# A change to a kernel

A Trainium2 kernel in raw Bass. Each change is traced through the code before it is run; then its result is given, and at the end why.

## The inputs

From the reference program:

~~~python
D_MODEL = 2048
BATCH = 1
SEQ = 256
DEPTH = 4
GRID_W = 64
CTX_LEN = 256
N_MIXERS = 3
EPS = 1e-6
F_GROUPS = 4
M_HEADS = 8
M_DQK = D_MODEL // (2 * M_HEADS)
M_DV = D_MODEL // M_HEADS
M_QK = M_HEADS * M_DQK
M_V = M_HEADS * M_DV
M_CHUNK = 64
M_IN = 2 * M_QK + 3 * M_V + 4 * M_HEADS
A_HEADS = 16
A_KV = 4
A_HD = 128
A_GROUP = A_HEADS // A_KV
A_Q = A_HEADS * A_HD
A_KVW = A_KV * A_HD
A_IN = 2 * A_Q + 2 * A_KVW
A_BLOCK = 128
A_ROT_AXIS = A_HD // 2
ROPE_THETA = 10000.0
N_FNET = (DEPTH + 2) // 3
N_MLSTM = (DEPTH + 1) // 3
N_ATTN = DEPTH // 3
DEPTH_2 = 1
N_HEADS = 16
HEAD_DIM = 64
N_KV = 4
HEADS_PER_KV = N_HEADS // N_KV
ATTN_WIDTH = N_HEADS * HEAD_DIM
KV_WIDTH = N_KV * HEAD_DIM
N_NSA_BRANCHES = 3
CMP_BLOCK = 32
CMP_STRIDE = 16
CMP_HIDDEN = 4 * HEAD_DIM
SEL_BLOCK = 64
N_SEL = 16
N_FORCED_LOCAL = 2
WINDOW = 512
Q_CHUNK = 32
FORCE_BONUS = 1e4
NEG_INF = -1e30
ROPE_THETA_2 = 500000.0
ROPE_DIM = HEAD_DIM // 4
HEAD_OUT_WIDTH = D_MODEL // N_HEADS
def setup_inputs(seed=0):
    out = dict(first_inputs(seed))
    for name, value in second_inputs(seed + 1).items():
        if name != "x":
            out[name + "_2"] = value
    return out
def setup_inputs(seed=0):
    import zlib
    import numpy as np
    out = dict(_drawn_inputs(seed))
    spreads = {}
    factors = {'norm_g': 3.314,
     'mlstm_hn': 8.0,
     'attn_qn': 8.0,
     'attn_kn': 8.0,
     'q_norm_g_2': 8.0,
     'k_norm_cmp_g_2': 8.0,
     'k_norm_slc_g_2': 8.0,
     'k_norm_swa_g_2': 8.0,
     'cmp_pos_emb_k_2': 8.0,
     'cmp_pos_emb_v_2': 6.128,
     'b_router_group_2': 8.0,
     'b_router_expert_2': 5.835}
    for name, (base, spread) in spreads.items():
        noise = np.random.default_rng([zlib.crc32(name.encode()), seed]).standard_normal(out[name].shape)
        drawn = base * np.exp(spread * noise) if base else spread * noise
        out[name] = __import__('jax').numpy.asarray(drawn.astype(out[name].dtype))
    for name, factor in factors.items():
        out[name] = (out[name] * factor).astype(out[name].dtype)
    return out
~~~

## The kernel

This version passes the check below. Parts that the changes do not touch are left out, as marked.

~~~python
import itertools
import numpy as np
import concourse.bass as bass
from concourse import mybir
from contextlib import ExitStack
F32 = mybir.dt.float32
I32 = mybir.dt.int32
F32R = mybir.dt.float32r
BF16 = mybir.dt.bfloat16
ALU = mybir.AluOpType
ACT = mybir.ActivationFunctionType
AX = mybir.AxisListType.X
EPS = 1e-6
NB = 16
TWO_PI_A = 6.28125
# ... lines 16 to 22 stand in the diff
NADA = 256
NG0 = 4
GP = 8
GC = GP // 4
class Sig:
# ... lines 28 to 32 left out
    def up(self, sig, *names):
        sig.n += sig.step
        for name in names:
            self.now.setdefault(name, []).append((sig.sem, sig.n))
        return sig.sem, sig.step
    def at(self, *names):
        return [t for name in names for t in self.known[name]] if self.known else []
# ... lines 40 to 46 left out
        self.engine, self.seen = engine, {}
    def wait_ge(self, *tokens):
        for group in tokens:
            for sem, value in group:
                if value > self.seen.get(id(sem), 0):
                    self.seen[id(sem)] = value
                    self.engine.wait_ge(sem, value)
# ... lines 54 to 58 left out
def program(nc, I, out):
    with ExitStack() as stack:
        _program(nc, I, out, stack)
def _program(nc, I, out, stack):
    def sb(name, shape, dt=F32):
        return stack.enter_context(nc.sbuf_tensor(name, shape, dt))
    def sig(name, step=1):
        return Sig(stack.enter_context(nc.semaphore(name)), step)
    XD = nc.dram_tensor("xd", (NB, 128, 512), F32, kind="Internal").ap()
    XT = nc.dram_tensor("xtok", (256, 2048), F32, kind="Internal").ap()
    with ExitStack() as layers:
        HT, YT, WR, WH, WL, SCB = (layers.enter_context(nc.sbuf_tensor(name, shape, dt)) for name, shape, dt in (
            ("HT", [128, 2, NB, 512], F32R), ("YT", [128, NB, 512], F32), ("WR", [128, R, 1024], F32),
            ("WH", [128, NP, 1024], F32R), ("WL", [128, NP, 1024], F32R), ("SCB", [128, 2, 2048], F32)))
    HH_, HL_ = HT[:, 0], HT[:, 1]
    E_XS = sb("E_XS", [128, 2, NB, 512])
    E_RING = sb("E_RING", [128, 8192])
    E_DYN = sb("E_DYN", [128, 8192])
# ... lines 77 to 83 stand in the diff
    IDN = sb("IDN", [128, 128])
    ONE = sb("ONE", [128, 128])
    EPSC = sb("EPSC", [128, 1])
    SML = sb("SML", [128, 640])
    MSK = sb("MSK", [128, 1])
    NMSK = sb("NMSK", [128, 1])
    EPSS = sb("EPSS", [128, 1])
    EPSQ = sb("EPSQ", [128, 1])
    M_CS = sb("M_CS", [128, 552], F32R)
    RT = sb("RT", [128, 4])
    psum = [stack.enter_context(nc.psum_tensor(f"PS{i}", [128, 512], F32)) for i in range(8)]
    mm_done, hi_done, act_done = sig("mm_done"), sig("hi_done"), sig("act_done")
    lo_done = sig("lo_done")
    dve_done, ada_done, pool_done = sig("dve_done"), sig("ada_done"), sig("pool_done")
# ... lines 98 to 103 left out
    const_landed = {n: sig(f"const_{n}_landed", 16) for n in (
        "ident", "first", "gains", "c2", "ct0", "ct3", "mlstm", "attn", "masks", "pos", "nsa_c", "who", "w2", "kc",
        "vc", "ks", "kw", "r_w", "moe")}
# ... lines 107 to 110 left out
    L = Ledger()
    place = {}
    plan = {"src": [], "split": [], "raw": {}, "slots": [], "slot": [], "before": {}, "held": {}, "first": {},
            "slot4": {}, "ada": [], "sp": [], "moe": {}, "ring": None, "done": False, "ready": False}
    SQR = [AR[:, NAR - 512 * (i + 1):NAR - 512 * i] for i in range(2)]
    MOR = [AR[:, NAR - 1024 + 256 * i:NAR - 768 + 256 * i] for i in range(4)]
    RS = AR[:, NAR - 1536:NAR - 1024]
# ... lines 118 to 122 left out
    def carver(end=NAR - 1536):
        at = [0]
        def carve(size, shape=None, **kw):
            at[0] += size
            assert at[0] <= end, at
            ap = AR[:, at[0] - size:at[0]]
            return ap.rearrange(shape, **kw) if shape else ap
        return carve
    cv = carver()
    F_Z = [*(cv(512) for _ in range(4)), *(AR[:, NAR - 1536 + 512 * i:NAR - 1024 + 512 * i] for i in range(2))]
    F_TMP = [cv(512) for _ in range(2)]
    F_SD = [cv(516, "p (c s n) -> p c s n", c=2, s=2) for _ in range(2)]
    F_Q = [cv(258, "p (s n) -> p s n", s=2) for _ in range(2)]
# ... lines 136 to 146 stand in the diff
    M_ACOL = SML[:, 0:160].rearrange("p (t r) -> p t r", t=4)
    M_ECOL = SML[:, 160:320].rearrange("p (t r) -> p t r", t=4)
# ... lines 149 to 154 stand in the diff
    A_KT = cv(2048, "p (g n) -> p g n", g=4)
    A_PM = [cv(1024, "p (t n) -> p t n", t=2) for _ in range(2)]
    A_PT = [cv(1024, "p (s n) -> p s n", s=4) for _ in range(2)]
    A_QT = [YT[:, 12 + 2 * i:14 + 2 * i, 0:256] for i in range(2)]
    A_RAW = A_PM[1].rearrange("p t n -> p (t n)")
# ... lines 160 to 174 left out
    cv = carver(NAR)
    N_QB = cv(2048, "p (n t) -> p n t", n=8)
    N_KD = [cv(1024, "p (g t) -> p g t", g=4) for _ in range(2)]
    N_VV = cv(1024, "p (t n) -> p t n", t=2)
    N_QN = [cv(512) for _ in range(2)]
    N_SQ = cv(60)
    N_PM = cv(1024)
    N_CMP = cv(480, "p (t n) -> p t n", t=2)
    N_CST = cv(276)
    N_CC = [cv(60, "p (g n) -> p g n", g=4) for _ in range(2)]
    N_TC = cv(64, "p (c t n) -> p c t n", c=2, t=2)
    N_PW = [cv(272) for _ in range(3)]
    N_OT = cv(256)
    N_WHO = cv(1024, "p (n e) -> p n e", n=8)
    N_PT = WR[:, 4, :].rearrange("p (a n) -> p a n", a=4)
    N_KR = [N_PT[:, 2 * i:2 * i + 2, :] for i in range(2)]
    N_PS = [[N_PM[:, 0:256].rearrange("p (r n) -> p r n", r=2), N_PM[:, 512:1024].rearrange("p (r n) -> p r n", r=2)],
# ... lines 192 to 199 left out
    N_ST = [SML[:, 432 + 16 * i:448 + 16 * i] for i in range(8)]
# ... lines 201 to 224 left out
    E_RW = AR[:, 8192:8512]
# ... lines 226 to 236 left out
    E_S = AR[:, 8512:10240]
# ... lines 238 to 245 left out
    E_IN = AR[:, 8192:10240].rearrange("p (b n) -> p b n", b=8)
# ... lines 247 to 249 left out
    E_ROUND = [flat.rearrange("p (j n) -> p j n", n=512) for flat in (AR[:, 0:8192], E_RING[:])] + [E_XS[:, 0]]
# ... lines 251 to 260 left out
    def tile_of(u, j):
        return landing(u, slice(j, j + 1)).rearrange("p j a n -> p (j a) n" if u == 2 else "p j n -> p (j n)")
# ... lines 263 to 274 left out
        at = 256 * (1 - half) + 32 * (j % 8)
# ... lines 276 to 317 left out
    S2Q = AR[:, 8204:8718]
    S2 = S2Q[:, 2:514].rearrange("p (k n) -> p k n", n=32)[:, :, 0:2]
    SEL = SML[:, 64:68]
    ADAP = [*(AR[:, 1024 * i:1024 * i + 1024] for i in range(6)), WR[:, 3, :], WR[:, 4, :]]
    ADAW = [WR[:, 3, :], WR[:, 4, :]]
    ADAL = [AR[:, 4620:5644], AR[:, 5644:6668], AR[:, 7180:8204]]
# ... lines 324 to 326 left out
        at = sum(map(len, LATER.values()))
# ... lines 328 to 334 left out
    def rows_of(c):
        return (AR[:, 7180:7692] if c < N1 else AR[:, 0:512] if late_rows(c) else SQR[0])[:, 0:32 * GP]
# ... lines 337 to 360 left out
    def tensor_program(e):
# ... lines 362 to 393 left out
        def three(ps, job, wh, wl, c, cols, last=15):
# ... lines 395 to 432 left out
        def high(tag, c, tb=None):
# ... lines 434 to 436 left out
        def first_piece(tag, c0, banks, weight, block, ready, last):
            for c in (c0, c0 + 1):
                for m, ps in enumerate(banks):
                    w.wait_ge(L.at(*ready(c, m)))
                    for part in (0, 1):
                        e.matmul(ps, *weight(part, c - c0, m, block(HH_, c, m)), start=c == 0 and part == 0, stop=False)
            for c in (c0, c0 + 1):
                w.wait_ge(L.at(("h", tag, c)))
                for m, ps in enumerate(banks):
                    i = e.matmul(ps, *weight(0, c - c0, m, block(HL_, c, m)), start=False, stop=c == last)
            return i
        def kproject(tag, jobs, sources, cols, ready="h", between=()):
# ... lines 449 to 451 left out
            def columns(q, s, ms):
# ... lines 453 to 455 left out
                for m in ms:
                    if q == 0:
                        banks.append(acc(jobs[m]))
                    n = slice(128 * m, 128 * m + 128)
# ... lines 460 to 636 left out
        def across(j):
            lg = [place[("lg", tb)] if j else bank(4 + tb, ("lg", tb)) for tb in range(2)]
            w.wait_ge(L.at(("x", "nsa", j), "r_wg"))
            for tb in range(2):
                t = slice(256 + 128 * tb, 384 + 128 * tb)
# ... lines 642 to 645 left out
        def turn_x(j, tx):
            for tb in range(2):
                t = slice(256 + 128 * tb, 384 + 128 * tb)
# ... lines 649 to 682 left out
        def halved(ps, s, tag, g, tb, ks):
            wh, wl = (part_of(W, s).rearrange("p (k n) -> p k n", n=256) for W in (WH, WL))
            w.wait_ge(L.at(("lo", s)))
            t = slice(128 * tb, 128 * tb + 128)
            for k in ks:
# ... lines 688 to 693 left out
        def first_gates():
# ... lines 695 to 706 left out
            def chunk(c, then={}):
# ... lines 708 to 710 left out
                for k, ps in enumerate(gates):
                    b = slice(128 * k, 128 * k + 128)
# ... lines 713 to 841 left out
        def mlstm():
# ... lines 843 to 847 left out
            def vo(h):
                tproject(("vo", h), I["m_vo"][h], 1, ALL, acc if h else wrk)
            def z_(h, b):
                hproject(("z", 2 * h + b), I["m_z"][2 * h + b], 1)
            vo(0)
# ... lines 853 to 860 left out
            for h in range(8):
# ... lines 862 to 865 left out
                for d in range(2):
                    ps = bank(4 + d, ("cb", h, d))
                    row = 32 * d + h
                    w.wait_ge(L.at("m_c"))
                    e.matmul(ps[:], M_ONE[:, row:row + 1].to_broadcast([104, 128]), M_C, start=True,
                             stop=True).then_inc(*L.up(mm_done, ("full", ("cb", h, d))))
                for k in range(4):
                    c0 = 0 if k < 2 else 256
                    ps = bank(6 + k % 2, ("S", h, k))
                    w.wait_ge(L.at(("qe", h), ("ke", h)))
                    e.matmul(ps[:, 0:512 - c0], qk[:, 1, 128 * k:128 * k + 128], qk[:, 0, c0:512], start=True,
                             stop=True).then_inc(*L.up(mm_done, ("full", ("S", h, k)), ("qk_used", h)))
# ... lines 878 to 883 left out
                    elif k == 3 and h < 7:
                        k_(h + 1)
                for tb in range(4):
                    for d in range(2):
                        ps = bank(4 + (2 * tb + d) % 4, ("pv", h, tb, d))
# ... lines 889 to 897 stand in the diff
                else:
                    z_(h, 1)
                for b in range(2):
                    ps = bank(6 + b, ("mt", h, b))
                    for tb in range(4):
# ... lines 903 to 906 left out
        def attn():
# ... lines 908 to 937 left out
            def values(h):
                g = slice(128 * (h // 4), 128 * (h // 4) + 128)
                ps = wrk(("ao", h))
                w.wait_ge(L.at(("pt", h), ("av", "e")))
                for tb in range(2):
                    t = slice(128 * tb, 128 * tb + 128)
# ... lines 944 to 977 left out
                def at():
                    turn_keys(g)
                    turn_keys(g + 1)
# ... lines 981 to 987 left out
        def nsa():
# ... lines 989 to 1059 left out
            def pool_out(n):
# ... lines 1061 to 1069 left out
                for k in range(2):
                    w.wait_ge(L.at(("pl", 2 * g + k)))
# ... lines 1072 to 1170 left out
        def moe():
# ... lines 1172 to 1190 left out
            def late(half):
                ps = bank(7, ("e_late", half))
                w.wait_ge(L.at("e_late"))
                for b in range(4 * half, 4 * half + 4):
                    s = slice(128 * b, 128 * b + 128)
# ... lines 1196 to 1323 left out
    def scalar_program(e):
# ... lines 1325 to 1337 left out
        def cut_to(n):
            while cut[0] < min(n, len(plan["split"])):
# ... lines 1340 to 1344 left out
                e.activation(part_of(WH, s), place_of(plan["slot"][p])[:, 0:width(s)], ACT.Copy, scale=1.0).then_inc(
# ... lines 1346 to 1386 left out
        def split_norm(tag, before):
            def high(j, part):
                shifted(tag, j, part, ALL, [("full", ("out", before, 15, part))])
            def last_square(part, ready):
                w.wait_ge(L.at(("sum", before, 13), ready))
                t = slice(256 * part, 256 * part + 256)
# ... lines 1393 to 1414 left out
        def first_norm():
# ... lines 1416 to 1421 left out
            for u in range(8):
# ... lines 1423 to 1428 left out
                for j in (2 * u, 2 * u + 1):
                    if j == 1:
                        w.wait_ge(L.at(("full", ("rs", "x0")), ("mo", 0, 1)))
                        e.activation(RS, place[("rs", "x0")][:], ACT.Copy, scale=1.0).then_inc(
# ... lines 1433 to 1462 left out
        def split_y(tag, n, cols, free):
            a, b = cols
            w.wait_ge(L.at(("y", tag, n)), L.at(*free))
            e.activation(HH_[:, n, a:b], YT[:, n, a:b], ACT.Copy, scale=1.0).then_inc(
# ... lines 1467 to 1491 left out
        def rows_out(j):
            w.wait_ge(L.at(("full", ("tx", j)), ("full", ("po", 15))))
            e.activation(TX[:, :, 128 * j:128 * j + 128], place[("tx", j)][:, 0:256].rearrange("p (t n) -> p t n", t=2),
                         ACT.Copy, scale=1.0).then_inc(*L.up(act_done, ("rowx", j), ("free", ("tx", j))))
            e.activation(HH_[:, j, 0:256], place[("tx", j)][:, 0:256], ACT.Copy, scale=1.0).then_inc(
# ... lines 1497 to 1501 left out
        def adap_row(c):
# ... lines 1503 to 1506 left out
            e.activation(rows_of(c), place[("adr", c)][:, 0:32 * GP], ACT.Copy, scale=1.0).then_inc(
                *L.up(act_done, ("adrow", c), ("free", ("adr", c))))
        def first_row(b):
            w.wait_ge(L.at(("full", ("adr", 0, b))))
            e.activation(rows_of(0)[:, 128 * b:128 * b + 128], place[("adr", 0, b)][:, 0:128], ACT.Copy, scale=1.0).then_inc(
                *L.up(act_done, ("adrow", 0, b), ("free", ("adr", 0, b))))
        def odds(tag, g, tb):
# ... lines 1514 to 1516 left out
            e.activation(s[:, 0:1], ps[:, 0:1], ACT.Copy, scale=1.0).then_inc(*L.up(act_done, ("ab", tag, g)))
            e.activation(d, ps[:, 256:512], ACT.Copy, scale=1.0).then_inc(
# ... lines 1519 to 1523 left out
        def spread_in(v, q):
            w.wait_ge(L.at(("full", ("sc", v, q))))
            e.activation(SCB[:, v, 512 * q:512 * q + 512], place[("sc", v, q)][:], ACT.Copy, scale=1.0).then_inc(
# ... lines 1527 to 1532 left out
        def fnet(tag, before, jj, cols, free):
# ... lines 1534 to 1546 left out
            for kind, n in F_ORDER(tag):
# ... lines 1548 to 1552 left out
                elif kind == "mix":
                    for i in range(2):
# ... lines 1555 to 1559 left out
                        e.activation(F_Q[i][:, 0:ns, 1:128], ps[:, 0:256 * ns].rearrange("p (s t) -> p s t", s=ns)[:, :, 129:256],
                                     ACT.Copy, scale=MSK[:] if i == 0 else 1.0).then_inc(
                            *L.up(act_done, ("odd", tag, n, i)))
                elif kind == "gate":
# ... lines 1564 to 1569 left out
                    if in_halves(job):
                        w.wait_ge(L.at(("full", job)), L.at(*free))
                        e.activation(F_TMP[n % 2][:, 256:512], place[job][:, 256:512], ACT.Copy, scale=1.0).then_inc(
# ... lines 1573 to 1589 left out
        def mlstm():
            split_norm(1, 0)
            along(("first", 1))
            r = slice(0, 40)
# ... lines 1594 to 1604 left out
            e.activation(M_E1[r], M_E1[r], ACT.Ln, bias=ONE[r, 0:1], scale=1.0).then_inc(*L.up(act_done, "m_ln"))
            def q_(h):
# ... lines 1607 to 1611 left out
                e.activation(M_QK[h % 2][:, 0, :], place[("q", h)][:], ACT.Copy, scale=ASC).then_inc(
                    *L.up(act_done, ("qe", h), ("free", ("q", h))))
            def k_(h):
                if h:
                    along(("k", h))
                w.wait_ge(L.at(("full", ("k", h))))
                e.activation(M_QK[h % 2][:, 1, :], place[("k", h)][:], ACT.Copy, scale=1.0).then_inc(
                    *L.up(act_done, ("ke", h), ("free", ("k", h))))
            def vo(h):
                along(("vo", h))
# ... lines 1622 to 1628 stand in the diff
                if n:
                    along(("z", n))
                if n == 15:
                    for m in range(4):
                        split_y(1, m, ALL, [("full", ("z", 15))])
# ... lines 1634 to 1636 left out
            k_(0)
            z_(0)
            cut_to(plan[("vo", 0)][0] + 6)
            w.wait_ge(L.at("m_c", "m_a"))
            e.activation(M_MX[r], M_MX[r], ACT.Exp, scale=-1.0).then_inc(*L.up(act_done, "m_e"))
# ... lines 1642 to 1653 stand in the diff
                        z_(2 * h + 1)
                    elif k == 2 and h < 7:
                        q_(h + 1)
                    elif k == 3 and h < 7:
                        k_(h + 1)
# ... lines 1659 to 1668 left out
                if h < 7:
                    vo(h + 1)
# ... lines 1671 to 1675 left out
        def attn():
# ... lines 1677 to 1692 left out
            e.activation(A_KS, A_KS, ACT.Sqrt, bias=EPSC[:], scale=1.0 / 128).then_inc(*L.up(act_done, "ks"))
            def scaled_keys(tbs):
                w.wait_ge(L.at("kscale"))
                for tb in tbs:
                    w.wait_ge(L.at(("kroped", tb)))
                    for g in range(4):
                        k = A_KN[tb][:, 128 * g:128 * g + 128]
                        e.activation(k, k, ACT.Copy, scale=A_KS[:, 4 * tb + g:4 * tb + g + 1]).then_inc(
                            *L.up(act_done, ("kn", tb)))
            def turned_keys(g):
                w.wait_ge(L.at(("full", ("kt", g))))
                e.activation(A_KT[:, g, :], place[("kt", g)][:], ACT.Copy, scale=1.0).then_inc(
# ... lines 1705 to 1723 left out
            def turned_queries(j):
# ... lines 1725 to 1727 left out
                e.activation(A_QT[j % 2], place[("qt", j)].rearrange("p (h n) -> p h n", h=2), ACT.Copy, scale=1.0).then_inc(
# ... lines 1729 to 1739 left out
            def turned(h):
# ... lines 1741 to 1743 left out
                e.activation(A_PT[h % 2][:, 2:4, :], place[("at", h, 1)].rearrange("p (s n) -> p s n", s=2), ACT.Copy,
                             scale=1.0).then_inc(*L.up(act_done, ("pt", h), ("free", ("at", h, 1))))
            def head(h):
                w.wait_ge(L.at(("full", ("yt", h))))
                e.activation(HH_[:, h, 0:256], place[("yt", h)][:, 0:256], ACT.Copy, scale=0.5).then_inc(
# ... lines 1749 to 1799 left out
        def gainnorm(tag, before, dst, free):
            root(before, 256)
            cut_to(plan["first"][tag] + NP - 1)
            for j in range(NB):
# ... lines 1804 to 1807 left out
                e.activation(dst(j), MOR[j % 4][:, 0:256], ACT.Copy, scale=1.0).then_inc(
                    *L.up(act_done, ("hh", tag, j)))
        def nsa():
            gainnorm("nsa", 3, lambda j: HH_[:, j, 256:512], [("full", ("out", 3, 15))])
            def rope_in(job, src, gain, free, n=256, ends=()):
                w.wait_ge(L.at("nsa_c"), L.at(*free))
                e.activation(N_SQ[:, 0:n], src, ACT.Square, scale=1.0).then_inc(*L.up(act_done, ("sq", *job)))
                e.activation(N_QG[:, 0:n], src, ACT.Copy, scale=gain).then_inc(
# ... lines 1816 to 1830 left out
            def turned_heads(u):
                w.wait_ge(L.at(("full", ("nq", u, 0))))
                e.activation(N_QB[:, 4 * u:4 * u + 2, :], place[("nq", u, 0)].rearrange("p (n t) -> p n t", n=2), ACT.Copy,
# ... lines 1834 to 1846 left out
            def hidden_in(i, hb):
                w.wait_ge(L.at(("full", ("hid", i, hb))))
                e.activation(N_ST[2 * i + hb][:, 0:1], place[("hid", i, hb)][:, 60:61], ACT.Copy, scale=1.0).then_inc(
# ... lines 1850 to 1854 left out
            for u, job in ((0, ("n_q", 1)), (1, ("n_k",)), (2, ("n_v",))):
                s0 = plan[job][0]
                for q in range(7):
# ... lines 1858 to 1862 left out
                    if q == 6:
                        if u < 2:
                            turned_heads(u)
                        else:
                            w.wait_ge(L.at(("full", ("nk", 0)), ("t2", 0)))
                            e.activation(N_KR[0], place[("nk", 0)].rearrange("p (g t) -> p g t", g=2), ACT.Copy,
# ... lines 1869 to 1873 left out
            e.activation(N_PW[0][:, 0:60], place[("kc2",)][:, 0:60], ACT.Copy, scale=0.5).then_inc(
# ... lines 1875 to 1889 left out
            def merge(n, way):
# ... lines 1891 to 1894 left out
                if in_halves(job):
                    e.activation(o, place[job][:, 256:512], ACT.Copy, scale=1.0).then_inc(*L.up(act_done, ("half", job)))
# ... lines 1897 to 1902 left out
            def pool_out(n):
# ... lines 1904 to 1906 left out
                e.activation(N_QG, place[("po", n)][:, 0:256], ACT.Copy, scale=N_PSC[:, n:n + 1]).then_inc(
# ... lines 1908 to 1921 left out
            e.activation(SML[0:15, 60:316], place[("vc2",)][0:15, 0:256], ACT.Copy, scale=0.5).then_inc(
# ... lines 1923 to 1941 left out
            for p in range(8):
                for i in range(2):
# ... lines 1944 to 1951 left out
                    e.activation(n_pt(p, i)[:, 0:2, :], place[("na", h)].rearrange("p (a b) -> p a b", a=2), ACT.Copy,
# ... lines 1953 to 1964 left out
        def moe():
            def rows_in(c):
# ... lines 1967 to 1970 left out
                e.activation(out, place[("pk", c, 0)][:].rearrange("p (a n) -> p a n", a=2), ACT.Copy,
# ... lines 1972 to 1982 left out
            def copies(u, which):
                for j in which:
# ... lines 1985 to 1991 left out
                    e.activation(out, source, ACT.Copy, scale=1.0).then_inc(
# ... lines 1993 to 2001 left out
            def high_out(q, b):
# ... lines 2003 to 2006 left out
                e.activation(out_at(q, b)[0], place[("slots_out", q, b)][:, 0:256], ACT.Copy, scale=1.0).then_inc(
# ... lines 2008 to 2042 left out
    def vector_program(e):
# ... lines 2044 to 2047 left out
        def done(*names):
            return L.up(dve_done, *names)
        def tt(o, a, b, op, *names):
            e.tensor_tensor(o, a, b, op).then_inc(*done(*names))
        def ts(o, a, s1, s2, op0, op1, *names):
            e.tensor_scalar(o, a, s1, s2, op0, op1).then_inc(*done(*names))
# ... lines 2054 to 2057 left out
        def copy(o, a, *names):
            e.tensor_copy(o, a).then_inc(*done(*names))
# ... lines 2060 to 2064 left out
        def cut_to(n):
            while cut[0] < min(n, len(plan["split"])):
# ... lines 2067 to 2070 left out
                e.tensor_tensor(part_of(WL, s), place_of(plan["slot"][plan["split"][s]])[:, 0:width(s)],
                                part_of(WH, s).bitcast(F32), ALU.subtract).then_inc(
# ... lines 2073 to 2111 left out
        def bg(n):
            for _ in range(n):
                if todo:
                    l, part, b, half = todo.pop(0)
                    ada_block(l, 16 * part + b, [half])
                    if half and (l, part) == (0, 2) and b in (7, 15):
                        ada_finish(l, part, b - 7, b + 1)
                    elif half and b == 15:
                        ada_finish(l, part, 14 if l == 1 and part < 2 else 0, 16)
# ... lines 2121 to 2151 left out
        def transformed(tag, g, tb):
# ... lines 2153 to 2156 left out
            tt(d[:, 1:256], even, d[:, 1:256], ALU.subtract, ("ab", tag, g), ("free", ("dft", tag, g, tb)))
        def first_norm():
# ... lines 2159 to 2161 left out
            def low(m, j, a, b, v):
                w.wait_ge(L.at(("hh", 0, m)))
                stt(HL_[:, j, a:b], MOR[m % 4], MOD[:, 0, j, v:v + 1], HHF[:, j, a:b], ALU.add, ALU.subtract,
                    ("h", 0, j), ("hm", 0, m))
            for u in range(8):
# ... lines 2167 to 2189 left out
                if u == 1:
                    w.wait_ge(L.at(("full", ("sc", 1, 2))))
                    copy(SCB[:, 1, 1024:1536], place[("sc", 1, 2)][:], ("scb", 1, 2), ("free", ("sc", 1, 2)))
# ... lines 2193 to 2209 left out
        def modnorm(tag, before, cols):
# ... lines 2211 to 2215 left out
            def low(m, j, a, b, v):
# ... lines 2217 to 2219 left out
                stt(HL_[:, j, a:b], MOR[m % 4][:, 0:b - a], MOD[:, tag, j, v:v + 1], HHF[:, j, a:b], ALU.add,
                    ALU.subtract, ("h", tag, j), ("hm", tag, m))
# ... lines 2222 to 2239 left out
        def last_half(tag):
            job, t = ("out", tag, 15, 1), slice(256, 512)
# ... lines 2242 to 2246 left out
        def split_norm(tag, before):
            settle(tag, 1)
            late = []
            def scale(j, part):
                m, t = 2 * j + part, slice(256 * part, 256 * part + 256)
# ... lines 2252 to 2258 left out
            def low():
                j, part = late.pop(0)
                m, t = 2 * j + part, slice(256 * part, 256 * part + 256)
                w.wait_ge(L.at(("hh", tag, m)))
                stt(HL_[:, j, t], MOR[m % 4], MOD[:, tag, j, 1 - part:2 - part], HHF[:, j, t], ALU.add, ALU.subtract,
# ... lines 2264 to 2292 left out
        def split_y(tag, n, cols):
            a, b = cols
            w.wait_ge(L.at(("yh", tag, n)))
            tt(HL_[:, n, a:b], YT[:, n, a:b], HHF[:, n, a:b], ALU.subtract, ("ys", tag, n))
        def square_sum(tag, n):
            w.wait_ge(L.at(("sq", tag, n)), L.last(dve_done))
            r, x = (RS, SQR[n % 2]) if tag in ("x0", 0, 1, 3) else (RA, SQR[n % 2][:, 0:256])
            if n == 0:
                copy(r, x, ("sum", tag, n))
            else:
                tt(r, r, x, ALU.add, ("sum", tag, n))
        def low_rows(j):
            w.wait_ge(L.at(("rhi", j)))
            tt(HL_[:, j, 0:256], place[("tx", j)][:, 0:256], HHF[:, j, 0:256], ALU.subtract, ("rowl", j), ("free", ("tx", j)))
        def outproject(tag, cols):
# ... lines 2308 to 2310 left out
            for n in range(NB):
# ... lines 2312 to 2318 left out
                if tag != 2 or n >= 4:
                    if some:
                        cut_to(ahead(job) - 1)
                        bg(1)
# ... lines 2323 to 2353 left out
                if tag == "nsa" and n == 12:
                    w.wait_ge(L.at("moe"))
                    copy(E_ONE, ONE[:])
                    copy(E_UPP, JUNK[:, 640:768], "moe_r")
# ... lines 2358 to 2363 left out
                if some:
                    bg(some - 1)
# ... lines 2366 to 2380 left out
        for v, q in ((0, 0), (0, 2), (1, 0)):
            w.wait_ge(L.at(("full", ("sc", v, q))))
            copy(SCB[:, v, 512 * q:512 * q + 512], place[("sc", v, q)][:], ("scb", v, q), ("free", ("sc", v, q)))
        w.wait_ge(L.last(dve_done), L.at("const", "first"))
        def fnet(tag, before, jj, cols):
# ... lines 2386 to 2401 left out
            def apart(g):
                for i in range(2):
# ... lines 2404 to 2407 left out
                    if i == 0:
                        tt(F_SD[i][:, 0, 0:ns, :], even, q, ALU.add)
                        tt(F_SD[i][:, 1, 0:ns, :], even, q, ALU.subtract, *names)
# ... lines 2411 to 2414 left out
            def mul(n):
# ... lines 2416 to 2421 left out
                if b >= 2:
                    q = F_Q[1][0:1, 0:ns, :]
                    names = [("sp", tag, g), ("free", ("mid", tag, g))] if b == 3 else []
                    tt(near[0:1], mid, q, ALU.subtract if b == 2 else ALU.add)
                    tt(far[0:1], mid, q, ALU.add if b == 2 else ALU.subtract, *names)
# ... lines 2427 to 2436 left out
            for kind, n in F_ORDER(tag):
# ... lines 2438 to 2444 left out
                elif kind == "gate" and in_halves(("gate", tag, n)):
                    job, z = ("gate", tag, n), F_TMP[n % 2][:, 256:512]
                    along(job)
                    bg(2)
# ... lines 2449 to 2452 left out
                elif kind == "gate":
# ... lines 2454 to 2456 left out
                    bg(2 if n < 15 else 0)
# ... lines 2458 to 2466 left out
                else:
                    apart(n)
                    bg(1 if n < 3 else 0)
            for n in range(12, NB):
                split_y(tag, n, cols)
            outproject(tag, cols)
        def mlstm():
# ... lines 2474 to 2480 stand in the diff
                n = min(128, 552 - at)
                tt(M_CS[:, at:at + n], ONE[:, 0:n], ONE[:, 0:n], ALU.subtract)
            w.wait_ge(L.last(dve_done))
            copy(M_ONE[r], IDN[r, 0:40])
            copy(M_ONE[64:104], IDN[r, 0:40])
# ... lines 2486 to 2490 left out
            tt(M_LF[r], M_LF[r], M_E1[r], ALU.subtract)
            s0 = plan[("vo", 0)][0]
# ... lines 2493 to 2505 left out
            tt(M_E1[r], M_CU[r], M_MX[r], ALU.subtract)
            tt(M_IG[r], M_IG[r], M_CU[r], ALU.subtract, "m_a")
            w.wait_ge(L.last(dve_done))
            copy(M_C[r], M_E1[r])
            w.wait_ge(L.last(dve_done))
            tt(M_C[64:104], M_E1[r], M_C[r].bitcast(F32), ALU.subtract, "m_c")
            w.wait_ge(L.at(("xst", 0)))
            def z_(n):
                if n:
                    along(("z", n))
                if n < 15:
                    bg(2 if n else 0)
# ... lines 2518 to 2521 left out
                if n == 15:
                    for m in range(4, 9):
                        split_y(1, m, ALL)
            def vo(h):
                along(("vo", h))
# ... lines 2527 to 2535 stand in the diff
                    bg(1)
            z_(0)
            along_vo(0, 3)
            vo(0)
            w.wait_ge(L.at(("full", ("gt",))))
            copy(SML[:, 0:320], place[("gt",)][:, 0:320], ("free", ("gt",)))
            w.wait_ge(L.last(dve_done))
            for h in range(8):
                w.wait_ge(L.at(*(("full", ("cb", h, d)) for d in range(2))))
                if h:
                    w.wait_ge(L.at(("p_used", h - 1)))
# ... lines 2547 to 2561 stand in the diff
                        z_(2 * h + 1)
                    elif k == 2 and h < 7:
                        along(("q", h + 1))
# ... lines 2565 to 2571 stand in the diff
                    for d in range(2):
                        ps = place[("pv", h, tb, d)]
                        s = M_ST[(2 * tb + d) % 4][:, 0:1]
                        den = ps[:, 256:257]
                        w.wait_ge(L.at(("full", ("pv", h, tb, d))))
# ... lines 2577 to 2590 left out
                if h < 7:
                    bg(1)
# ... lines 2593 to 2606 left out
                if h < 7:
                    vo(h + 1)
# ... lines 2609 to 2611 left out
        def attn():
# ... lines 2613 to 2624 left out
            for q in range(1, 8):
                cut_to(s0 + q + NP)
                bg(1 if q > 5 else 0)
            w.wait_ge(L.at(("full", ("av",))))
            s0 = plan[("ak",)][0]
            for q in range(8):
                cut_to(s0 + q + NP)
                if q == 0:
                    for tb in range(4):
                        copy(A_VT[:, tb, :], place[("av", tb)][:], ("av", "e"), ("free", ("av", tb)))
                else:
                    bg(1)
# ... lines 2637 to 2659 left out
            w.wait_ge(L.at("ks"))
            recip(A_KS, A_KS, "kscale")
            def turned_keys(g):
                w.wait_ge(L.at(("full", ("kt", g))))
                copy(A_KT[:, g, :], place[("kt", g)][:], ("kte", g), ("free", ("kt", g)))
# ... lines 2665 to 2684 left out
            def turned(h):
# ... lines 2686 to 2692 left out
                copy(A_PT[h % 2][:, 0:2, :], place[("at", h, 0)].rearrange("p (s n) -> p s n", s=2), ("pt", h),
                     ("free", ("at", h, 0)))
            def values(h):
# ... lines 2696 to 2698 left out
                for tb in range(2):
                    t = slice(128 * tb, 128 * tb + 128)
# ... lines 2701 to 2703 left out
            def head(h):
                w.wait_ge(L.at(("yh", 2, h)))
                stt(HL_[:, h, 0:256], place[("yt", h)][:, 0:256], 0.5, HHF[:, h, 0:256], ALU.mult, ALU.subtract,
                    ("ys", 2, h), ("free", ("yt", h)))
            for q in range(7):
# ... lines 2709 to 2711 left out
                elif q % 2:
                    bg(1)
            pair(0)
            for j in range(1, 8):
                a, b = 2 * j - 2, 2 * j - 1
                s0 = plan[("qz", j)][0]
                for q in range(8):
# ... lines 2719 to 2737 left out
                    if q < 7:
                        bg(1)
# ... lines 2740 to 2763 left out
        def gainnorm(tag, before, gain, dst):
# ... lines 2765 to 2767 left out
            def low(j):
                if j % 2 == 0:
                    w.wait_ge(L.at(("hh", tag, j)))
                    hi, lo = dst(j)
                    tt(lo, MOR[j % 4], hi, ALU.subtract, ("h", tag, j), ("hm", tag, j))
# ... lines 2773 to 2789 left out
        def nsa():
# ... lines 2791 to 2796 left out
            def angles():
                w.wait_ge(L.at("pos", "nsa_c"))
                copy(N_PF, N_PI)
# ... lines 2800 to 2806 left out
                copy(N_KF, N_KI)
# ... lines 2808 to 2811 left out
                ts(N_RR, N_RR, PI_F, -PI_F, ALU.min, ALU.max, "rr")
            def tables():
                w.wait_ge(L.at("sin", "cos"))
                c, s = (x[:, 0:32].rearrange("p (t n) -> p t n", t=2) for x in (N_COS, N_SIN))
                copy(N_TC[:, 0, :, :], c)
                scaled(N_TC[:, 1, :, 0:8], s[:, :, 0:8], -1.0, ALU.mult)
                copy(N_TC[:, 1, :, 8:16], s[:, :, 8:16])
                for g in range(4):
                    copy(N_CC[0][:, g, :], N_COS[:, 32:47])
                    copy(N_CC[1][:, g, :], N_SIN[:, 32:47], "ccs")
            def by_64(ap):
                return ap.rearrange("p (h n) -> p h n", n=64)
            def sums(u, job):
                if u:
                    w.wait_ge(L.at(("qn_used", u - 1)))
                for tb in range(2):
# ... lines 2828 to 2833 left out
                    else:
                        for br in range(2):
                            gain = N_GR[:, 64 + 64 * br:128 + 64 * br].rearrange("p (a n) -> p a n", a=1)
                            b = slice(256 * br, 256 * br + 256)
# ... lines 2838 to 2857 left out
            def turned_heads(u):
                w.wait_ge(L.at(("full", ("nq", u, 1))))
                copy(N_QB[:, 4 * u + 2:4 * u + 4, :], place[("nq", u, 1)].rearrange("p (n t) -> p n t", n=2), ("qb", u),
                     ("free", ("nq", u, 1)))
            def strides(i):
                w.wait_ge(L.at("w2", ("xst", "fin"), ("t2", i)))
                for u in range(2):
                    for g in range(4):
                        copy(N_MV[i][:, 8 * u:8 * u + 8, 15 * g:15 * g + 15].rearrange("p r n -> p n r"),
                             N_KD[i][:, g, :].rearrange("p (m r) -> p m r", r=16)[:, u:u + 15, 0:16:2],
                             ("mv", i))
                copy(N_MV[i][:, :, 60:61], N_POS[:, i, :].rearrange("p (j a) -> p j a", a=1), ("mv", i))
# ... lines 2870 to 2882 left out
            for i, name in enumerate(("n_kc", "n_vc")):
                for b in range(2):
                    w.wait_ge(L.at(("full", (name, b))))
                    copy(N_KR[i][:, b, :], place[(name, b)][:, 0:256], ("kr", i), ("free", (name, b)))
# ... lines 2887 to 3029 left out
            def masked(p, i):
                h = 2 * p + i
                w.wait_ge(L.at(("np_used", h - 2) if p else ("qn_used", 2)))
                for tb in range(2):
# ... lines 3034 to 3036 left out
                    pp, s = N_PS[i][tb], N_ST[(2 * h + tb) % 8]
# ... lines 3038 to 3041 left out
                    e.reduce_max(s[:, 0:2], pp, AX).then_inc(*done())
                    w.wait_ge(L.last(dve_done))
                    scaled(s[:, 2:4], s[:, 0:2], -ISC, ALU.mult, ("nm", h, tb))
            def normed(p, i):
                h = 2 * p + i
                for tb in range(2):
                    pp, s = N_PS[i][tb], N_ST[(2 * h + tb) % 8]
# ... lines 3049 to 3327 left out
    def gpsimd_program(e):
        w = Once(e)
        def done(*names):
            return L.up(pool_done, *names)
# ... lines 3332 to 3334 left out
        def modnorm(tag, cols):
            segs = segments(cols)
            for j in range(NB):
                if on_pool(cols, j, 0):
                    m = len(segs) * j + len(segs) - 1
                    w.wait_ge(L.at(("mo2", tag, m)))
                    e.tensor_tensor(HL_[:, j, 256:512], MOR[m % 4], HHF[:, j, 256:512], ALU.subtract).then_inc(
# ... lines 3342 to 3344 left out
        e.memset(ONE[:], 1.0).then_inc(*done("const"))
# ... lines 3346 to 3358 left out
        def mlstm():
            modnorm(1, ALL)
            def vo(h):
                w.wait_ge(L.at(("oe", h)))
# ... lines 3363 to 3380 left out
        def gainnorm(tag, dst):
            for j in range(1, NB, 2):
                w.wait_ge(L.at(("hh", tag, j)))
                hi, lo = dst(j)
                e.tensor_tensor(lo, MOR[j % 4], hi, ALU.subtract).then_inc(*done(("h", tag, j), ("hm", tag, j)))
        def nsa():
# ... lines 3387 to 3413 left out
            def pool(n):
# ... lines 3415 to 3426 left out
                e.tensor_tensor(N_PL[:, n, :], cur[:, 16:272], u[:, 16:272], ALU.subtract).then_inc(
# ... lines 3428 to 3447 left out
    def sync_program(e):
        w = Once(e)
        at = [plan["split"][plan["first"][3]], 0]
        passed = set()
        def load_expert(u, i):
            w.wait_ge(L.at(*dead_before(u)))
            source = I["e_w"][8 * u + i]
            if u == 2:
                k = slice(4 * (i % 4), 4 * (i % 4) + 4)
                place, source = E_XS[:, i // 4, k, 256:512], source.rearrange("p (j n) -> p j n", n=256)
            else:
                place, source = landing(u, slice(2 * i, 2 * i + 2)), source.rearrange("p (j n) -> p j n", n=512)
# ... lines 3460 to 3491 left out
        for kind, *x in plan["sp"]:
# ... lines 3493 to 3502 left out
            elif kind == "rows":
                q = slice(512 * x[0], 512 * x[0] + 512)
# ... lines 3505 to 3576 left out
    block = stack.enter_context(nc.Block())
# ... lines 3578 to 3595 left out
def _fourier_order():
    k = np.arange(1, 128)
    one = np.concatenate([[0], k, [256], 256 - k, [128], 512 - k, [384], 256 + k])
    return np.concatenate([512 * g + one for g in range(4)])
def _evens_first(n):
    return np.arange(n).reshape(-1, 256, 2).transpose(0, 2, 1).reshape(n)
def _constants():
# ... lines 3603 to 3613 left out
    ph = 2 * np.pi * (np.outer(t, t) % 256) / 256
    ct, st = np.cos(ph) / 32, np.sin(ph) / 32
# ... lines 3616 to 3654 left out
def layout(x, c, ctx, c_ctx, ada_w, ada_b, norm_g, fnet_w_gate, fnet_w_out, mlstm_w_in,
# ... lines 3656 to 3695 left out
    for at, src in ((0, 0), (64, 8), (32, 16), (96, 24)):
# ... lines 3697 to 3715 left out
    at = [0]
# ... lines 3717 to 3722 left out
    ks, vs, kw, vw = cut(256), cut(256), cut(256), cut(256)
    A["n_k"] = _rows(np.concatenate([ks, kw], 1))
# ... lines 3725 to 3751 left out
    gu = np.concatenate([w_expert_gate_2[0], w_expert_up_2[0]], 2).reshape(8, 2, 16, 128, 512).transpose(2, 0, 3, 1, 4).copy()
    gu[2] = gu[2].reshape(4, 2, 128, 2, 2, 256).transpose(4, 0, 2, 1, 3, 5).reshape(8, 128, 2, 512)
    dn = w_expert_down_2[0].reshape(8, 2, 2, 128, 8, 256).transpose(4, 0, 3, 1, 2, 5)
    A["e_w"] = np.concatenate([gu.reshape(128, 128, 1024), dn.reshape(64, 128, 1024)])
    return A
def kernel(**inputs):
# ... lines 3758 to 3764 stand in the diff
    program(nc, aps, out)
    r = _run(nc, [arrays], core_ids=[0])
    y = r.results[0]["out"]
    return np.ascontiguousarray(y[0:1024].reshape(1, 256, 2048)[:, :, np.argsort(_evens_first(2048))])
~~~

## The check

Each version is built for the chip and then run in the instruction-level simulator with its race detector on. The run must end, and the outputs must be finite and agree with the reference within bounds. A version can fail by a data race, a semaphore race, a deadlock, NaN or inf, wrong values, a read of memory that it has not written, or a refusal by the build. The simulator fills memory that was never written with NaN and refuses most reads of bytes that still belong to an earlier tile. The race detector takes semaphore waits and drains, with what follows from them, as order. Queue order serves between TensorE's matmuls and transposes, except in the row-tile case below; on another engine it does not order a compute instruction's write after an earlier compute instruction's read, whatever the distance. It also counts as data races, when nothing orders them, two engines on one PSUM bank and 32-partition quadrant, reads included; two matmuls from different row tiles of one tiling mode into one bank and quadrant; and two Pool instructions in which different Q7 cores both read or both write the same 16 partitions, the cores being counted from each operand's start partition. A wait on an engine's compute instruction covers its earlier compute instructions. Most reads of SBUF or PSUM bytes last written under another tensor's name are refused, padding included.

## Change 1, to the kernel above

~~~diff
--- before.py
+++ after.py
@@ -16,7 +16,7 @@
 TWO_PI_B = 0.0019350051879882812
 TWO_PI_C = float(2 * np.pi - 6.28125 - 0.0019350051879882812)
 PI_F = 3.1415925
-NAR = 10272
+NAR = 13344
 R, NP = 5, 3
 NS = 5
 NU = 24
@@ -77,7 +77,9 @@
     E_HID = sb("E_HID", [128, 3072])
     E_SEL = sb("E_SEL", [128, 4096], F32R)
     JUNK = sb("JUNK", [128, 768])
-    AR = sb("AR", [128, NAR])
+    with ExitStack() as plain:
+        AR = plain.enter_context(nc.sbuf_tensor("AR", [128, NAR], F32))
+    ARR = sb("ARR", [128, NAR], F32R)
     MOD = sb("MOD", [128, 4, 48, 2])
     ADAB = sb("ADAB", [128, 4, 48])
     NG = sb("NG", [128, 4, 16])
@@ -136,11 +138,14 @@
     F_CT = AR[:, 6668:7180].rearrange("p (c n) -> p c n", c=2)
     cv = carver()
     M_QK = [cv(1024, "p (a n) -> p a n", a=2) for _ in range(2)]
-    M_V = cv(4 * 257, "p (t n) -> p t n", t=4)
+    cv(4 * 258)
     M_O = cv(1024, "p (t n) -> p t n", t=4)
     M_HH = cv(1024, "p (t n) -> p t n", t=4)
     M_P = [cv(1536) for _ in range(2)]
     M_E2 = cv(512)
+    M_VH, M_VL = (ARR[:, at:at + 1032].rearrange("p (t n) -> p t n", t=4) for at in (2048, 11784))
+    M_PH = [ARR[:, 8712 + 1536 * d:10248 + 1536 * d] for d in range(2)]
+    M_PL = [ARR[:, 5128 + 1536 * d:6664 + 1536 * d] for d in range(2)]
     M_IG, M_LF = M_P[0][:, 0:512], M_P[0][:, 512:1024]
     M_C, M_ONE = M_CS[0:104, 0:512], M_CS[0:104, 512:552]
     M_CU, M_MX, M_E1 = M_P[0][:, 1024:1536], M_P[1][:, 0:512], M_P[1][:, 512:1024]
@@ -149,6 +154,11 @@
     M_GB, M_HN = SML[:, 320:321], SML[:, 321:337]
     M_ST = [SML[:, 340 + 16 * i:356 + 16 * i] for i in range(4)]
     M_PC = [0, 512, 1024, 1280]
+    M_USED = {(0, 0): (0, 512), (0, 1): (0, 512), (1, 0): (128, 512), (1, 1): (0, 512),
+              (2, 0): (0, 256), (2, 1): (0, 128), (3, 0): (128, 256), (3, 1): (0, 256)}
+    def m_span(k, d):
+        a, b = M_USED[k, d]
+        return slice(M_PC[k] + a, M_PC[k] + b), slice(a, b)
     M_KEYS = {0: ([0], [0, 1]), 1: ([0, 1], [1]), 2: ([0, 1, 2], [0, 1, 2, 3]), 3: ([0, 1, 2, 3], [0, 1, 3])}
     cv = carver()
     A_VT = cv(2048, "p (t n) -> p t n", t=4)
@@ -889,9 +899,11 @@
                         ks = M_KEYS[tb][d]
                         for m, k in enumerate(ks):
                             c = M_PC[k] + 128 * tb - (0 if k < 2 else 256)
-                            w.wait_ge(L.at(("p", h, k, d), ("ve", h), ("one", "v")))
-                            i = e.matmul(ps[:, 0:257], M_P[d][:, c:c + 128], M_V[:, k, :], start=m == 0,
-                                         stop=m == len(ks) - 1)
+                            ph, pl = M_PH[d][:, c:c + 128], M_PL[d][:, c:c + 128]
+                            w.wait_ge(L.at(("p", h, k, d), ("ve", h)))
+                            e.matmul(ps[:, 0:258], ph, M_VH[:, k, :], start=m == 0, stop=False)
+                            e.matmul(ps[:, 0:258], ph, M_VL[:, k, :], start=False, stop=False)
+                            i = e.matmul(ps[:, 0:258], pl, M_VH[:, k, :], start=False, stop=m == len(ks) - 1)
                         i.then_inc(*L.up(mm_done, ("full", ("pv", h, tb, d)), ("p_used", h), ("v_used", h)))
                 if h < 7:
                     vo(h + 1)
@@ -1622,7 +1634,10 @@
                 w.wait_ge(L.at(("full", ("vo", h))))
                 if h:
                     w.wait_ge(L.at(("o_used", h - 1)))
+                    w.wait_ge(L.at(("v_used", h - 1)))
                 for tb in range(4):
+                    e.activation(M_VH[:, tb, 0:256], place[("vo", h, tb)][:, 0:256], ACT.Copy, scale=1.0).then_inc(
+                        *L.up(act_done, ("vh", h, tb)))
                     e.activation(M_O[:, tb, :], place[("vo", h, tb)][:, 256:512], ACT.Tanh, scale=0.5).then_inc(
                         *L.up(act_done, ("oe", h), ("oe", h, tb), ("free", ("vo", h, tb))))
             def z_(n):
@@ -1642,12 +1657,16 @@
             vo(0)
             for h in range(8):
                 for k in range(4):
-                    n = 512 if k < 2 else 256
                     for d in range(2):
-                        p = M_P[d][:, M_PC[k]:M_PC[k] + n]
+                        p = M_P[d][:, m_span(k, d)[0]]
                         w.wait_ge(L.at(("pt", h, k, d)))
                         e.activation(p, p, ACT.Exp, scale=1.0).then_inc(*L.up(act_done, ("pe", h, k, d)))
                 for k in range(4):
+                    for d in range(2):
+                        at = m_span(k, d)[0]
+                        w.wait_ge(L.at(("pp", h, k, d)))
+                        e.activation(M_PH[d][:, at], M_P[d][:, at], ACT.Copy, scale=1.0).then_inc(
+                            *L.up(act_done, ("ph", h, k, d)))
                     if k == 0 and h:
                         z_(2 * h)
                     elif k == 1 and h < 7:
@@ -2474,7 +2493,6 @@
             split_norm(1, 0)
             w.wait_ge(L.at("mlstm"))
             scaled(M_HN, M_HN, 0.5, ALU.mult)
-            e.memset(M_V[:, :, 256:257], 1.0).then_inc(*done(("one", "v")))
             along(("first", 1))
             r = slice(0, 40)
             for at in range(0, 552, 128):
@@ -2527,9 +2545,14 @@
                 w.wait_ge(L.at(("full", ("vo", h))))
                 if h:
                     w.wait_ge(L.at(("v_used", h - 1)))
+                else:
+                    one = ONE[:, 0:8].rearrange("p (t n) -> p t n", t=4)
+                    copy(M_VH[:, :, 256:258], one)
+                    tt(M_VL[:, :, 256:258], one, one, ALU.subtract)
                 for tb in range(4):
-                    w.wait_ge(L.at(("oe", h, tb)))
-                    copy(M_V[:, tb, 0:256], place[("vo", h, tb)][:, 0:256], ("ve", h), ("free", ("vo", h, tb)))
+                    w.wait_ge(L.at(("vh", h, tb), ("oe", h, tb)))
+                    tt(M_VL[:, tb, 0:256], place[("vo", h, tb)][:, 0:256], M_VH[:, tb, 0:256].bitcast(F32), ALU.subtract,
+                       ("ve", h), ("free", ("vo", h, tb)))
             def along_vo(h, first):
                 for q in range(first, 8):
                     cut_to(plan[("vo", h)][0] + q + NP)
@@ -2547,15 +2570,23 @@
                 for k in range(4):
                     c0 = 0 if k < 2 else 256
                     for d in range(2):
-                        p = M_P[d][:, M_PC[k]:M_PC[k] + 512 - c0]
-                        ts(p, place[("cb", h, d)][:, c0:512], M_ACOL[:, k, 32 * d + h:32 * d + h + 1], 0.0,
+                        at, (a, b) = m_span(k, d)[0], M_USED[k, d]
+                        p = M_P[d][:, at]
+                        ts(p, place[("cb", h, d)][:, c0 + a:c0 + b], M_ACOL[:, k, 32 * d + h:32 * d + h + 1], 0.0,
                            ALU.add, ALU.min, ("pt", h, k, d), *([("free", ("cb", h, d))] if k == 3 else []))
+                def lows(k):
+                    for d in range(2):
+                        at = m_span(k, d)[0]
+                        w.wait_ge(L.at(("ph", h, k, d)))
+                        tt(M_PL[d][:, at], M_P[d][:, at], M_PH[d][:, at].bitcast(F32), ALU.subtract, ("p", h, k, d))
                 for k in range(4):
+                    if k:
+                        lows(k - 1)
                     for d in range(2):
-                        c0 = 0 if k < 2 else 256
-                        p = M_P[d][:, M_PC[k]:M_PC[k] + 512 - c0]
+                        at, s = m_span(k, d)
+                        p = M_P[d][:, at]
                         w.wait_ge(L.at(("pa", h, k, d), ("full", ("S", h, k))))
-                        tt(p, p, place[("S", h, k)][:, 0:512 - c0], ALU.mult, ("p", h, k, d), ("free", ("S", h, k)))
+                        tt(p, p, place[("S", h, k)][:, s], ALU.mult, ("pp", h, k, d), ("free", ("S", h, k)))
                     if k == 0 and h:
                         z_(2 * h)
                     elif k == 1 and h < 7:
@@ -2565,7 +2596,10 @@
                         bg(2)
                     elif k == 3 and h < 7:
                         along(("k", h + 1))
-                        bg(2)
+                        bg(1)
+                lows(3)
+                if h < 7:
+                    bg(1)
                 if h:
                     w.wait_ge(L.at(("hh_used", h - 1)))
                 for tb in range(4):
@@ -3758,7 +3792,7 @@
     import concourse.bacc as _bacc
     from concourse.bass_utils import run_bass_kernel_spmd as _run
     arrays = layout(**{k: np.asarray(v) for k, v in inputs.items()})
-    nc = _bacc.Bacc("TRN2", target_bir_lowering=False, num_devices=1)
+    nc = _bacc.Bacc("TRN2", target_bir_lowering=False, num_devices=1, dynamic_dma_scratch_size=4096)
     aps = {k: nc.dram_tensor(k, a.shape, mybir.dt.from_np(a.dtype), kind="ExternalInput").ap()
            for k, a in arrays.items()}
     out = nc.dram_tensor("out", (3584, 512), F32, kind="ExternalOutput").ap()
~~~

### Trace

1. The diff, in order.
   - NAR goes from 10272 to 13344, which moves SQR, MOR, RS, F_Z[4:6] and the carver ends.
   - AR is allocated in a closed stack, and ARR (F32R, same shape) follows it.
   - M_V becomes a 1032-wide gap, with new views M_VH, M_VL, M_PH and M_PL on ARR.
   - M_USED and m_span narrow the spans of P.
   - The pv matmul becomes three F32R matmuls of 258 columns.
   - ACT vo: adds a `v_used` wait and the M_VH write.
   - ACT head loop: narrowed exp, and a copy to M_PH on `pp`.
   - DVE: the M_V memset is gone. vo writes the ones, the zeros and M_VL. The head loop gains `lows(k)`, and one bg(1) moves.
   - The DMA scratch is set to 4096.

2. Space is close, so it is added in bytes. HT 65536, YT 32768, WR 20480, WH and WL 24576, SCB 16384 make 159744. E_XS, E_RING, E_DYN, E_HID and E_SEL make 65536+32768+32768+12288+16384 = 159744, in the same place. JUNK is 3072, MOD 1536, ADAB 768, NG 256, IDN and ONE 1024, SML 2560, M_CS 2208, RT 16, plus a few words. AR was 41088: about 212.3 KB against about 212,800 bytes (224 KiB less 16 KiB). The new AR is 53376, which is +12288. The scratch falls by 16384-4096 = 12288. The slack is unchanged, provided ARR lies on AR. AR's stack closes just before ARR of equal size is opened, the same form as `layers` against E_XS. Space closes.

3. Is the smaller scratch safe? The Trainium skill's DMA page ties that carveout to descriptors of DMAs issued from GpSimd; those from SP and ACT use none. The printed transfers sit in `sync_program`. Whether Pool issues any is in left-out lines.

4. Layout. M_QK is 0-2048, the gap 2048-3080, M_O 3080-4104, M_HH 4104-5128, M_P[0] 5128-6664, M_P[1] 6664-8200, M_E2 8200-8712. M_VH at 2048 fills exactly the gap. M_PL at 5128 + 1536d is exactly M_P[d]. M_PH takes 8712-11784 and M_VL 11784-12816. Now RS is 11808-12320, SQR[1] 12320-12832, SQR[0] 12832-13344. So M_VL overlaps RS, SQR[1] and MOR[0:2], but not SQR[0].

5. Does M_VL meet a live RS or MOR? Its first write is in DVE vo(0), behind `("full", ("vo", 0))`. That projection consumes all normalised tiles, so the MOR readers have finished. The next RS and SQR uses belong to the out projection, whose squares follow matmuls issued after head 7's pv. Ordered on both sides.

6. Spans against M_KEYS, with c = M_PC[k] + 128·tb, less 256 for k≥2. k=0: d0 tb 0..3 gives 0-512; d1 tb 0,2,3 is within 0-512. k=1: d0 tb 1,2,3 gives 128-512; d1 all four. k=2: d0 tb 2,3 gives 0-256; d1 tb 2 gives 0-128. k=3: d0 tb 3 gives 128-256; d1 tb 2,3 gives 0-256. M_USED equals these in each case, so every stationary column is written.

7. Could a reader of P go outside the spans? Exp, pp, ph and lows all use m_span. The step behind `("pa", h, k, d)` is Pool code in left-out lines. Diagonal blocks (k=1 at 128-256, k=2 at 0-128, k=3 at 128-256) lie inside the spans for both d. A full-width Pool read would touch k=1, d=0, columns 0-128, but no printed line shows one.

8. Names. M_P is written under AR by `ts`, exp and `tt ... ("pp", ...)`. ACT reads AR and writes M_PH under ARR. lows reads M_P under AR and M_PH under ARR, then writes M_PL under ARR over the same elements. PE reads only ARR. At head 1, `ts` rewrites the same span under AR before exp reads it. M_VH columns 0:256 come from ACT and 256:258 from DVE's `copy`; M_VL gets both parts from DVE, all under ARR. No read finds the other name's bytes.

9. Ordering of P. Head 0, k=0: DVE pp(0), ACT waits pp and writes ph(0), DVE lows(0) waits ph, so ACT's read of M_P precedes the in-place write. DVE's own read of its pp result is also covered through ACT. Head 3, k=2 runs the same way. Rewriting at h+1: DVE waits `("p_used", h)` before `ts`. ACT's next M_PH write needs pp(h+1), which follows that wait. At h=7, lows(3) stands outside the loop and runs, giving PE its last p token.

10. Ordering of V. ACT waits `v_used` of h-1 before M_VH. DVE waits `("vh", h, tb)` and `("oe", h, tb)` before touching the vo bank and M_VH columns 0:256, so ACT and DVE are never on that bank together. PE waits only on `ve`, a DVE token whose producer waited on ACT, and the DVE ones written earlier are covered too. `("one", "v")` left the PE wait together with its memset; no printed reader remains.

11. Deadlock? In a middle head ACT runs ph(0), z(2h), ph(1), z(2h+1), ph(2), q, ph(3), k. DVE runs pp(0), z(2h), lows(0), pp(1), z(2h+1), lows(1), pp(2), q, lows(2), pp(3), k, lows(3). PE runs S(0), z, S(1), z, S(2), q, S(3), k, pv. ph(1) needs pp(1), which needs S(1), which follows z(2h), whose parts ACT cuts before ph(1). S(2) needs bank 6 freed by pp(0), S(3) bank 7 by pp(1); both come earlier. ph(3) needs S(3), which follows the q projection, cut earlier. No cycle. The bg count stays at 2.

12. Operands and PSUM. 258 fp32 columns fit one 2 KiB bank. start is set only on the first of the group at m=0 and stop only on the last; the PSUM page of the Trainium skill has later matmuls add where the bits are set. Moving length 258 is even. All F32R operands are written by engine instructions with F32R outputs. Column 256 is P times one, from ph·1 + ph·0 + pl·1, and den still reads it. Dropping pl·vl is the usual split error.

13. Forecast: the riskiest access is the in-place M_PL write over M_P, closed by `w.wait_ge(L.at(("ph", h, k, d)))`. The remaining exposure is the unseen Pool mask and possible Pool DMAs. A pass is expected.

Verdict before the run: it passes the check (chance of passing: 80 in 100).

### Result

The version passed the check. It also gave the right result on a Trainium2 chip.

## Why change 1 passed

A near version failed with a data race:

~~~text
PsumBankConflict: PSUM bank conflict (core 0): DVE READ(PS6) and the earlier Activation READ(PS6) both use PSUM bank 6, partitions 0-31, and nothing orders them: the earlier instruction is Activation instruction #447 and engine DVE is only synchronized with Activation instructions through #446.
Prior Instruction I-25377 : ACT Activation out=[dt.float32@AR_set+3080:[[13344, 128], [1, 256]]] in=[dt.float32@PS6_set+256:[[512, 128], [1, 256]], 0, 0.5, 0] func=ActivationFunctionType.Tanh  update:S[act_done]++1
[cut]
~~~

From that version to this one:

~~~diff
--- before.py
+++ after.py
@@ -2551,5 +2551,5 @@
                     tt(M_VL[:, :, 256:258], one, one, ALU.subtract)
                 for tb in range(4):
-                    w.wait_ge(L.at(("vh", h, tb)))
+                    w.wait_ge(L.at(("vh", h, tb), ("oe", h, tb)))
                     tt(M_VL[:, tb, 0:256], place[("vo", h, tb)][:, 0:256], M_VH[:, tb, 0:256].bitcast(F32), ALU.subtract,
                        ("ve", h), ("free", ("vo", h, tb)))
~~~

The easiest place to break is the `vo` PSUM bank, which ACT now reads twice per `tb`: first a Copy of columns 0:256 into `M_VH` (`("vh", h, tb)`), then `ACT.Tanh` of columns 256:512 into `M_O` (`("oe", h, tb)`). DVE then subtracts from columns 0:256 of the same bank. The data DVE needs is ready at `vh`, but the bank is not free until the Tanh ends.

The line `w.wait_ge(L.at(("vh", h, tb), ("oe", h, tb)))` covers both. The near version waited only on `("vh", h, tb)`. Its message names the Tanh, with input `PS6_set+256` and output `AR_set+3080`, where `M_O` starts, as instruction #447, while DVE is synchronized only through #446, likely the `vh` Copy. The DVE side is likely the `tt` into `M_VL`, whose wait is the only line that differs. Disjoint columns do not help: two engines on one bank and quadrant conflict, reads included. That rule is in the check and the message, and the Trainium skill's PSUM page reports the ScalarE-read with VectorE-read pair colliding on trn2.

Elsewhere, `("ph", h, k, d)` keeps the in-place `M_PL` write after ACT's read of `M_P`, and `M_USED` covers every column that `M_KEYS` reads.

The trace in hindsight. The forecast was right. Step 10 decided it: DVE "waits `("vh", h, tb)` and `("oe", h, tb)` before touching the vo bank", and the `("oe", h, tb)` part of that wait is exactly what the near version lacked. Step 13 instead named the in-place `M_PL` write as riskiest; that write is also ordered. The byte total of about 212.3 KB, the offsets in step 4 and the spans in step 6 recount correctly. Steps 3 and 7 left open Pool DMAs under the smaller scratch and Pool's access behind `("pa", h, k, d)`; step 11 rested partly on left-out PE lines. The pass settles these for the simulated run, and the chip run gave the right result.

To carry over. When a change splits one engine's use of a PSUM bank into two reads, check that the other engine waits for the later one, even if its data is ready after the first and the columns are disjoint.
